# A change to a kernel

A Trainium2 kernel in raw Bass. Each change is traced through the code before it is run; then its result is given, and at the end why.

## The inputs

From the reference program:

~~~python
D_MODEL = 1024
BATCH = 1
SEQ = 256
DEPTH = 2
HEAD_DIM = 64
N_HEAD_SLOTS = D_MODEL // HEAD_DIM
MIX_WIDTH = N_HEAD_SLOTS * HEAD_DIM
HEADS_PER_MIXER = N_HEAD_SLOTS // 2
KV_HEADS = 2
GROUP = HEADS_PER_MIXER // KV_HEADS
HQ = HEADS_PER_MIXER * HEAD_DIM
KVW = KV_HEADS * HEAD_DIM
Q_BLOCK = 128
NSA_CMP_LEN = 32
NSA_CMP_STRIDE = 16
NSA_SEL_LEN = 64
NSA_SEL_TOP = 8
NSA_WINDOW = 512
NSA_FORCE = 1e4
SWA_WINDOW = 128
MOBA_BLOCK = 256
MOBA_TOP = 3
MOBA_Q_CHUNK = 32
REL_BUCKETS = 32
REL_MAX_DIST = 128
D_FF = ((8 * D_MODEL // 3 + 255) // 256) * 256
RMS_EPS = 1e-6
NEG = -1e30
AB_WIDTH = HQ + 6 * KVW + 3 * HEADS_PER_MIXER + HQ + 2 * KVW
CD_WIDTH = HQ + 2 * KVW + 3 * HQ
N_EVEN = (DEPTH + 1) // 2
N_ODD = DEPTH // 2
DEPTH_2 = 1
MIX_WIDTH_2 = D_MODEL
ATTN_WIDTH = MIX_WIDTH_2 // 2
N_Q_HEADS = ATTN_WIDTH // HEAD_DIM
N_KV_HEADS = 2
KV_WIDTH = N_KV_HEADS * HEAD_DIM
TOK_WIDTH = MIX_WIDTH_2 - ATTN_WIDTH
N_TOK_HEADS = TOK_WIDTH // HEAD_DIM
CHUNK = 128
def setup_inputs(seed=0):
    out = dict(first_inputs(seed))
    for name, value in second_inputs(seed + 1).items():
        if name != "x":
            out[name + "_2"] = value
    return out
def setup_inputs(seed=0):
    import zlib
    import numpy as np
    out = dict(_drawn_inputs(seed))
    spreads = {}
    factors = {'swa_sinks': 8.0,
     'b_ada_2': 5.744,
     'g_norm1_2': 5.083,
     'g_q_2': 8.0,
     'g_k_2': 8.0,
     'g_tok_v_2': 8.0,
     'b_s_2': 8.0,
     'g_attn_out_2': 7.397,
     'g_tok_out_2': 7.247,
     'g_norm2_2': 5.274,
     'b_conv_2': 8.0}
    for name, (base, spread) in spreads.items():
        noise = np.random.default_rng([zlib.crc32(name.encode()), seed]).standard_normal(out[name].shape)
        drawn = base * np.exp(spread * noise) if base else spread * noise
        out[name] = __import__('jax').numpy.asarray(drawn.astype(out[name].dtype))
    for name, factor in factors.items():
        out[name] = (out[name] * factor).astype(out[name].dtype)
    return out
~~~

## The kernel

This version passes the check below. Parts that the changes do not touch are left out, as marked.

~~~python
import math
from contextlib import ExitStack
import numpy as np
import concourse.bass as bass
from concourse import mybir
F32 = mybir.dt.float32
F32R = mybir.dt.float32r
ALU = mybir.AluOpType
ACT = mybir.ActivationFunctionType
AX = mybir.AxisListType.X
P = 128
D = 1024
KT = D // P
S = 256
QT = S // P
HD = 64
H = 8
G = 2
FF = 2816
FT = FF // P
REL = 32
NCMP, CLEN, CSTR = 15, 32, 16
# ... lines 23 to 25 left out
COPIES = 16
# ... lines 27 to 49 left out
for _name, _n in (("c", KT), ("modb", 6 * 24), ("normw", 11 * KT), ("sinks", H),
                  ("wga", KT * 24), ("pe", CLEN), ("gout", 8), ("gqk", 2),
# ... lines 52 to 60 left out
JOBS = [job for n, job in enumerate(MODS) if n not in ON_TENSOR]
JOBS_END = {"start": len(JOBS)}
for _name, _parts in (("ab", ((1, SCALE), (1, SHIFT), (0, GATE))),
# ... lines 64 to 70 left out
    JOBS_END[_name] = len(JOBS)
# ... lines 72 to 77 left out
def shape_constants():
# ... lines 79 to 99 left out
    ang_r = (t // 64).astype(np.float32)[:, None] * inv[None]
    ang_c = (t % 64).astype(np.float32)[:, None] * inv[None]
    ang = np.concatenate([ang_r, ang_r, ang_c, ang_c] * 2, -1).T
    put("cos", np.cos(ang))
    put("sin", np.sin(ang))
    tri = np.where(i[:, None] < i[None, :], 0.0, -BIG)
    put("stickmask", np.concatenate([tri, np.zeros((P, P)), tri], 1))
    q = np.arange(S)
    n = np.arange(16)
    dist = q[:, None] - (CSTR * n + CLEN - 1)[None]
    ok = (dist >= 0) & (n < NCMP)[None]
    put("rowvalid", ok.any(1).astype(np.float32).reshape(QT, P).T)
    sel = np.zeros((NCMP, P), np.float32)
    for h in range(H):
        for m in range(NCMP):
            sel[m, h * 16 + m] = 1.0
    put("select", sel)
    put("headmask", (i[:, None] // 16 == np.arange(H)[None]).astype(np.float32))
    far = 255 - np.arange(512)
    rel = np.zeros((REL + 2, 768), np.float32)
    rel[rel_bucket(far), np.arange(512)] = -1.0
    rel[REL, 0:512] = far < 0
    rel[REL + 1, 0:512] = far >= 128
    return c, rel
class Count:
    def __init__(self, sem):
        self.sem, self.n, self.i, self.per = sem, 0, None, 0
    def inc(self, ins):
        ins.then_inc(self.sem, 1)
        self.n += 1
        return ins
    def now(self):
        return self.n if self.i is None else self.i * self.per + self.n
    def enter(self, i, per):
        self.i, self.per, self.first = i, per, self.n
    def leave(self, turns):
        assert self.n - self.first == self.per, (self.n - self.first, self.per)
        self.n = self.first + turns * self.per
        self.i = None
def build_program(nc, A):
    with ExitStack() as ctx:
        def sb(name, shape, dt=F32):
            return ctx.enter_context(nc.sbuf_tensor(name, shape, dt))
        def sem(name):
            return ctx.enter_context(nc.semaphore(name))
        x = sb("x", [P, KT, S])
        hH = sb("hH", [P, KT, HW], F32R)
        hL = sb("hL", [P, KT, HW], F32R)
        raw = sb("raw", [P, RING, UW])
        wH = sb("wH", [P, RING, UW], F32R)
        wL = sb("wL", [P, RING, UW], F32R)
        modbuf = sb("modbuf", [P, 4, D])
        crow = sb("crow", [P, 2, D])
        proj = sb("proj", [P, 13, S])
        cw_values = [t.rearrange("p (l e) -> p l e", e=HD)
                     for t in (proj[:, 9:13, :].rearrange("p a s -> p (a s)"), modbuf[:, 3, :])]
        vt = sb("vt", [P, QT, 5, P])
        strips = sb("strips", [P, 8, S, 2])
# ... lines 158 to 164 stand in the diff
        sq = sb("sq", [P, 2, 512])
        lnms = sb("lnms", [P, S])
        rstd = sb("rstd", [P, S])
        aH = sb("aH", [P, 4, S], F32R)
        aL = sb("aL", [P, 4, S], F32R)
        gwH = sb("gwH", [P, KT, 24], F32R)
        gwL = sb("gwL", [P, KT, 24], F32R)
        con = sb("con", [P, CONST_COLS])
        par = sb("par", [P, PARAM_COLS])
        mv = sb("mv", [P, 6, KT])
        sc1 = sb("sc1", [P, 6, KT])
        gw1 = sb("gw1", [P, 6, KT])
        epst = sb("epst", [P, 1])
        nm = sb("nm", [P, 48, QT])
        sm = sb("sm", [P, 48, QT])
        rg = sb("rg", [P, H, QT])
        gt = sb("gt", [P, QT, 24])
        nsink = sb("nsink", [P, H])
        qgain = sb("qgain", [P, 1])
        sinkx = sb("sinkx", [P, H, QT])
        kc = sb("kc", [P, G, 16])
        vcs = sb("vcs", [16, P])
        cm = sb("cm", [P, 3, 16])
        small = sb("small", [P, 64])
        ucol = sb("ucol", [P, 2])
        fcol = sb("fcol", [P, 2, 2])
        qln = sb("qln", [P, 4, 4])
        qrs = sb("qrs", [P, 4, 4])
        bank = [ctx.enter_context(nc.psum_tensor(f"bank{i}", [P, 512], F32)) for i in range(8)]
        def const(name, rows=P):
            at, n = CONST[name]
            return con[0:rows, at:at + n]
        def param(name, rows=P):
            at, n = PARAM[name]
            return par[0:rows, at:at + n]
        def strip(n, cols=slice(0, S)):
            return strips[:, n // 2, cols, n % 2]
        ident, ones = const("ident"), const("ones")
        normw = param("normw").rearrange("p (n k) -> p n k", k=KT)
        modb = param("modb").rearrange("p (m j) -> p m j", j=24)
        cvec = param("c")
        conv = param("conv").rearrange("p (t c) -> p t c", c=8)
        xfl = x[:, :, :].rearrange("p k s -> p (k s)")
        ttf = tt.rearrange("p k s -> p (k s)")
        rel = strips[0:REL + 2, 0:2, :, :].rearrange("p a s j -> p (a s j)")[:, 0:768]
        par_landed = sem("par_landed")
        con_landed = sem("con_landed")
        x_landed = [sem(f"x_landed{i}") for i in range(2)]
        rel_landed = sem("rel_landed")
        cs_ready = sem("cs_ready")
        raw_full = [sem(f"raw_full{i}") for i in range(RING)]
        hi_ready = [sem(f"hi_ready{i}") for i in range(3)]
        lo_ready = [sem(f"lo_ready{i}") for i in range(3)]
        unit_used = [sem(f"unit_used{i}") for i in range(3)]
        mod_full = [sem(f"mod_full{i}") for i in range(2)]
        job_full = [sem(f"job_full{i}") for i in range(4)]
        start_full = [sem(f"start_full{i}") for i in range(16)]
        mod_used = sem("mod_used")
        c_landed = sem("c_landed")
        shift_psum = sem("shift_psum")
        kc_zero = sem("kc_zero")
        cw_landed = sem("cw_landed")
        cwv_landed = sem("cwv_landed")
        table_half = sem("table_half")
        table_out = sem("table_out")
        strips_landed = [sem(f"strips_landed{half}") for half in range(2)]
# ... lines 231 to 247 left out
        h_ready = sem("h_ready")
# ... lines 249 to 342 left out
        def ab_jobs(s):
            return min(JOBS_END["ab"], JOBS_END["start"] + 2 + 22 * (s + 1) // 14)
# ... lines 345 to 403 left out
        stick_sp = [otok[:, n, 512:896] for n in range(2)]
# ... lines 405 to 412 left out
        def cd_jobs(e):
            return JOBS_END["f0"] + min(2 * e // 3 if e < 18 else e - 7, 2 * KT)
# ... lines 415 to 419 left out
        strips_flat = strips[:, :, :, :].rearrange("p a s j -> p (a s j)")
# ... lines 421 to 432 left out
        def job_value(d):
            if d < JOBS_END["ab"]:
                return 16 * ((d - JOBS_END["start"]) // 2 + 1)
            return 16 * ((d - JOBS_END["ab"]) // 4 + 1)
        def job_buffer(d):
            if d < JOBS_END["start"]:
                q = ON_VECTOR[d]
                return start_slots[q], start_full[q], 16
            if d < JOBS_END["ab"]:
                n = (d - JOBS_END["start"]) % 2
                return modbuf[:, n, :], mod_full[n], job_value(d)
            n = (d - JOBS_END["ab"]) % 4
# ... lines 445 to 473 left out
        def wait_mods(eng, m, *parts):
            eng.wait_ge(mod_used, max(JOBS_DONE[m, part] for part in parts))
        block = ctx.enter_context(nc.Block())
        @block.sync
        def _(sp):
            def load_unit(p):
                if p >= N_UNITS:
                    return
                c = p % 3
                slot = p % RING
                if p >= 2 * RING:
                    sp.wait_ge(lo_ready[c], split_count(p - RING))
                else:
                    sp.wait_ge(mod_used, raw_freed[slot])
                sp.dma_start(raw[:, slot, :], A["weights"][p]).then_inc(raw_full[slot], 16)
            def load_job(d):
                if d >= JOBS_END["ab"] + 4:
                    sp.wait_ge(mod_used, d - 3)
                elif d >= JOBS_END["start"] + 2:
                    sp.wait_ge(mod_used, d - 1)
                elif d == JOBS_END["start"]:
                    sp.wait_ge(mod_used, ON_VECTOR.index(RING) + 1)
                else:
                    sp.wait_ge(unit_used[0], 2)
                dst, landed, _ = job_buffer(d)
                sp.dma_start(dst, A["mods"][d + len(ON_TENSOR)]).then_inc(landed, 16)
            def load_start_job(q):
                if 11 <= q < 15:
                    sp.wait_ge(mod_used, q - 8)
                sp.dma_start(start_slots[q], A["mods"][q]).then_inc(start_full[q], 16)
            def load_start_unit(e):
                sp.dma_start(start_units[e], A["weights"][e]).then_inc(unit_full[e], 16)
            class Cursor:
                job = JOBS_END["start"]
            def jobs_upto(n):
                while Cursor.job < n:
                    load_job(Cursor.job)
                    Cursor.job += 1
            sp.dma_start(crow[0:1, 1, :], A["c"][0:1, :]).then_inc(c_landed, 16)
            for half in range(2):
                ks = slice(half * KT // 2, (half + 1) * KT // 2)
                sp.dma_start(x[:, ks, :], A["xT"][:, ks, :]).then_inc(x_landed[half], 16)
            sp.dma_start(par[:, 0:PARAM_FIRST], A["params"][:, 0:PARAM_FIRST]).then_inc(par_landed, 16)
            sp.dma_start(rel, A["rel"]).then_inc(rel_landed, 16)
            load_start_job(0)
            load_start_job(1)
            load_start_unit(0)
            load_start_unit(1)
            load_start_job(2)
            load_start_job(3)
            load_start_job(15)
            for e in range(2, 6):
                load_start_unit(e)
            for q in range(4, 15):
                load_start_job(q)
            load_unit(6)
            sp.dma_start(par[:, PARAM_FIRST:PARAM_LATE], A["params"][:, PARAM_FIRST:PARAM_LATE]).then_inc(par_landed, 16)
            sp.dma_start(con[:, 0:CONST_FIRST], A["consts"][:, 0:CONST_FIRST]).then_inc(con_landed, 16)
# ... lines 532 to 549 stand in the diff
                load_unit(p)
            jobs_upto(JOBS_END["start"] + 5)
            load_unit(13)
            for s in range(AB_STEPS):
                if s == 6:
                    sp.dma_start(con[:, CONST_FIRST:], A["consts"][:, CONST_FIRST:]).then_inc(con_landed, 16)
                    sp.dma_start(par[:, PARAM_LATE:], A["params"][:, PARAM_LATE:]).then_inc(par_landed, 16)
                for e in AB_FILL[s]:
                    load_unit(e + RING)
                jobs_upto(ab_jobs(s))
            def ffn(phase):
                base = BASE[phase]
                d0 = JOBS_END["sb"] if phase == "f2" else JOBS_END[phase] - 5 * KT
                assert Cursor.job == d0
                for p in range(6, 10):
                    load_unit(base + p)
                jobs_upto(Cursor.job + jobs_of(phase, 0))
                load_unit(base + 10)
                load_unit(base + 11)
                for t in range(FT):
                    if t + 1 < FT:
                        jobs_upto(Cursor.job + jobs_of(phase, t + 1))
                    p = next_units(base, t) + RING
                    load_unit(p)
                    load_unit(p + 1)
                    if t >= 2:
                        load_unit(p + 2)
                    if phase == "f0" and t == 8:
                        sp.dma_start(crow[:, 1, :], bass.AP(A["c"].tensor, D, [[0, P], [1, D]])).then_inc(c_landed, 16)
            ffn("f0")
            for e in range(4, CD_UNITS):
                load_unit(BASE["cd"] + e + RING)
                jobs_upto(cd_jobs(e))
            ffn("f1")
            for e in range(4, SB_UNITS):
                load_unit(BASE["sb"] + e + RING)
                jobs_upto(JOBS_END["f1"] + min(KT, 2 * e // 3))
                if e == 4:
                    sp.dma_start(wst, A["w_s"]).then_inc(wst_landed, 16)
            ffn("f2")
            for b in range(4):
                sp.wait_ge(out_ready, b + 1)
                sp.dma_start(A["out"][:, 2 * b:2 * b + 2, :], tt[:, 2 * b:2 * b + 2, :]).then_inc(out_stored, 16)
            sp.wait_ge(out_stored, 64)
        @block.gpsimd
        def _(pool):
            nc.gpsimd.memset(warm, 1.0).then_inc(warm_ready, 1)
            nc.gpsimd.memset(kc[:, :, :], 0.0).then_inc(kc_zero, 1)
            nc.gpsimd.memset(epst[:, :], EPS).then_inc(eps_ready, 1)
            pool.wait_ge(rstd_ready, 1)
            nc.gpsimd.memset(cs, BIG).then_inc(cs_ready, 1)
            pool.wait_ge(table_out, 16)
            pool.wait_ge(mod_used, 11)
            pool.wait_ge(shift_psum, 1)
            for half in range(2):
                if half == 1:
                    pool.wait_ge(misc_taken, misc["cscore"] + 1)
                for a in (0, 4, 1, 5, 2, 6, 3, 7):
                    diag = bass.AP(A["table"].tensor, 4 * half * 1024 + 2 * (P - 1 - a),
                                   [[8 * 1024 - 2 * 8, COPIES], [1024, 4], [1, 2 * S]])
                    pool.dma_start(strips[a:P:8, 4 * half:4 * half + 4].rearrange("p a s j -> p a (s j)"),
                                   diag).then_inc(strips_landed[half], 16)
        @block.scalar
        def _(act):
# ... lines 614 to 645 left out
            def norm_a(a):
                n = NORMS.index(f"A{a}")
# ... lines 648 to 650 left out
            def first_row(k):
                act.wait_ge(xr_ready, k // 2 + 1)
                act.wait_ge(mod_used, ON_VECTOR.index(2 * k) + 1)
                if 2 * k + 1 in ON_TENSOR:
                    act.wait_ge(shift_psum, ON_TENSOR.index(2 * k + 1) + 1)
# ... lines 656 to 674 left out
            def raw_a(a, base):
                n = NORMS.index(f"A{a}")
# ... lines 677 to 792 left out
            for k in range(1, 7):
                first_row(k)
                first_high(k)
                if k == 4:
                    act.wait_ge(table_half, 1)
                    act.wait_ge(misc_taken, misc["table"] + 1)
                    act.dma_start(A["table"], pt[:, :, :].rearrange("p a b -> p (a b)")).then_inc(table_out, 16)
# ... lines 800 to 998 left out
            for q in range(QT):
                link(nc.scalar.activation(sn[:, q, :], otok[:, q, 0:512], ACT.Square,
# ... lines 1001 to 1028 left out
        def _(dve):
# ... lines 1030 to 1065 left out
            def jobs_upto(n):
                while lo.job < n:
                    do_job(lo.job)
                    lo.job += 1
# ... lines 1070 to 1077 left out
            def raw_low(a, k):
                dve.wait_ge(hH_ready, KT * a + k + 1)
                V.scalar_tensor_tensor(out=hL[:, k, 0:S], in0=x[:, k, :], scalar=sc1[:, a, k:k + 1],
                                       in1=hH[:, k, 0:S].bitcast(F32), op0=ALU.mult, op1=ALU.subtract).then_inc(h_ready, 1)
            def norm_a(a):
                n = NORMS.index(f"A{a}")
# ... lines 1084 to 1094 left out
            def norm_b(i, m, a, base):
# ... lines 1096 to 1118 left out
                for b in (2, 3):
                    add_pair(NORMS.index(f"A{a}"), b)
# ... lines 1121 to 1169 left out
            def take_o(j, a0, col, signal=None):
                dve.wait_ge(pv_done, a0 + H)
                for q in range(QT):
                    dst = otok[:, q, col:col + 512].rearrange("p (h d) -> p h d", d=HD)
# ... lines 1174 to 1184 left out
            def ffn(phase, m):
                base = BASE[phase]
                g0 = TILE0[phase]
                def job(n, t):
                    if n < jobs_of(phase, t):
                        jobs_upto(lo.job + 1)
                def step(t):
                    nxt = next_units(base, t)
                    dve.wait_ge(col_ready, g0 + t + 1)
                    if t == 0:
                        dve.wait_ge(rstd_ready, NORMS.index(f"A{m}") + 1)
# ... lines 1196 to 1233 left out
                        V.tensor_tensor(sn[:, t % 2, S:2 * S], sn[:, t % 2, 0:S], pr[:, t % 2, S:2 * S],
                                        ALU.mult).then_inc(af_ready, 1)
                        if nxt + 1 < N_UNITS:
                            split_low(nxt + 1)
                    dve.wait_ge(aH_ready, g0 + t + 1)
                    V.tensor_tensor(aL[:, t % 2, :], sn[:, t % 2, S:2 * S], aH[:, t % 2, :].bitcast(F32),
                                    ALU.subtract).then_inc(aL_ready, 1)
                    if phase != "f2":
                        split_low(nxt + 1)
                        job(1, t)
                        if t >= 2:
                            split_low(nxt + 2)
                for t in range(FT):
                    step(t)
                lo.at = base + 3 * FT + 4
                if phase != "f2":
                    split_upto(base + 3 * FT + 5)
            for half in range(2):
                dve.wait_ge(crow_psum, half + 1)
                V.tensor_copy(crow[:, 0, half * 512:(half + 1) * 512], bank[(3, 5)[half]][:, :]).then_inc(crow_ready, 1)
                add_pair(0, half)
            dve.wait_ge(par_landed, 16)
            link(V.tensor_scalar(nsink[:, :], param("sinks"), -1.0, None, ALU.mult))
            nw = normw[:, 0:8, :].rearrange("p (m n) k -> p m n k", n=2)
            V.scalar_tensor_tensor(out=sc1[:, 0:4, :], in0=modb[:, 0:4, KT:2 * KT], scalar=1.0, in1=nw[:, :, 0],
                                   op0=ALU.add, op1=ALU.mult)
            V.scalar_tensor_tensor(out=sc1[:, 4:6, :], in0=modb[:, 4:6, KT:2 * KT], scalar=1.0, in1=normw[:, 8:10, :],
                                   op0=ALU.add, op1=ALU.mult)
            V.tensor_tensor(gw1[:, 0:4, :], modb[:, 0:4, 2 * KT:24], nw[:, :, 1], ALU.mult)
            V.tensor_copy(gw1[:, 4:6, :], modb[:, 4:6, 2 * KT:24])
            link(V.tensor_copy(mv[:, :, :], modb[:, :, 0:KT]))
            def first_norm(b):
                V.tensor_tensor(tt[:, 2 * b:2 * b + 2, :], x[:, 2 * b:2 * b + 2, :],
                                bcast(rstd[:, :].unsqueeze(1), [P, 2, S]), ALU.mult).then_inc(xr_ready, 1)
            def first_low(k):
                dve.wait_ge(hH_ready, k + 1)
                V.tensor_tensor(hL[:, k, 0:S], tt[:, k, :], hH[:, k, 0:S].bitcast(F32),
                                ALU.subtract).then_inc(h_ready, 1)
            add_pair(0, 2)
            add_pair(0, 3)
            jobs_upto(1)
            dve.wait_ge(rstd_ready, 1)
            first_norm(0)
            jobs_upto(2)
            first_norm(1)
            jobs_upto(3)
            first_norm(2)
            first_norm(3)
            jobs_upto(4)
            first_low(0)
            first_low(1)
            jobs_upto(JOBS_END["start"])
            for k in range(2, 6):
                first_low(k)
            split_upto(7)
            first_low(6)
            first_low(7)
            dve.wait_ge(gw_ready, 1)
# ... lines 1292 to 1297 stand in the diff
            def compressed_input(e, n):
                dve.wait_ge(proj_done, e + 1)
                base_ap = proj[:, e, :]
                win = bass.AP(base_ap.tensor, base_ap.offset, [list(base_ap.ap[0]), [1, CLEN], [CSTR, NCMP]])
                V.tensor_tensor(pt[:, n, :].rearrange("p (l n) -> p l n", n=16)[:, :, 0:NCMP], win,
                                bcast(param("pe").unsqueeze(2), [P, CLEN, NCMP]), ALU.add).then_inc(kpe_ready, 1)
            def ab_neg(b):
                h, dst = ab_head(b), ab_neg_tile(b)
                which, first = (h, 3e38) if b < 16 else (8 + h, nsink[:, h:h + 1])
                if b == 16:
                    dve.wait_ge(strips_landed[1], 16 * (P // COPIES))
                dve.wait_ge(scores_psum, b + 1)
                if b >= 4:
                    dve.wait_ge(prob_ready, b - 3)
                bk = ab_score_bank(b)
                V.tensor_tensor_reduce(dst[:, 0:P], bk[:, 0:P], strip(which, slice(P, S)), 1.0, first,
                                       ALU.add, ALU.min, nm[:, b, 0:1])
                V.tensor_tensor_reduce(dst[:, P:3 * P], bk[:, P:3 * P], strip(which), 1.0, first,
                                       ALU.add, ALU.min, nm[:, b, 1:2]).then_inc(neg_ready, 1)
            def ab_weigh(s):
                t, sums = ab_heads(s)[0], sm[:, 2 * s:2 * s + 2, :]
                if s < 8:
                    dve.wait_ge(prob_ready, 2 * s + 2)
                    link(V.reciprocal(sums, sums))
                    gates = gt[:, :, :].rearrange("p q (g t j) -> p t j g q", g=G, j=3)[:, t, 1 + s % 2]
                    ins = V.tensor_tensor(sums, sums, gates, ALU.mult)
                else:
                    dve.wait_ge(sink_exp, 2 * (s - 8) + 2)
                    sink = sinkx[:, :, :].rearrange("p (g t) q -> p t g q", g=G)[:, t]
                    link(V.tensor_tensor(sums, sums, sink, ALU.add))
                    ins = V.reciprocal(sums, sums)
                ins.then_inc(weights_ready, 1)
                dve.wait_ge(weights_ready, s + 1)
                for b in (2 * s, 2 * s + 1):
                    p = ab_prob_tile(b)[:, P:3 * P]
                    V.tensor_scalar(p, p, sm[:, b, 1:2], None, ALU.mult).then_inc(weighed, 1)
            def ab_features_low(f):
                dve.wait_ge(fT_high, f + 1)
                high, low = (aH[:, f, :], aL[:, f, :]) if f < 4 else (hH[:, f - 4, 0:S], hL[:, f - 4, 0:S])
                V.tensor_tensor(low, ab_o_bank(f)[:, 0:S], high.bitcast(F32), ALU.subtract).then_inc(fT_ready, 1)
            dve.wait_ge(table_out, 16)
            dve.wait_ge(par_landed, 32)
            compressed_input(0, 0)
# ... lines 1341 to 1347 stand in the diff
                if 1 <= s <= 12:
                    ab_weigh(s - 1)
                    jobs_upto(ab_jobs(s - 1))
                for f in range(8):
                    if AB_FT_STEP[f] == s - 1:
                        ab_features_low(f)
                if s < 12:
                    ab_neg(2 * s)
                    ab_neg(2 * s + 1)
                if s == 0:
                    compressed_input(1, 1)
                if s == 1:
                    take("cmpk")
                    dve.wait_ge(kc_zero, 1)
                    link(V.tensor_copy(kc[0:HD, 0, 0:NCMP], bank[7][0:HD, 0:NCMP]))
                    taken(V.tensor_copy(kc[HD:P, 1, 0:NCMP], bank[6][HD:P, 0:NCMP]))
                if s == 2:
                    take("cmpv")
                    link(V.tensor_copy(vcs[0:NCMP, 0:HD], bank[7][0:NCMP, 0:HD]))
                    taken(V.tensor_copy(vcs[0:NCMP, HD:P], bank[6][0:NCMP, 0:HD]))
                split_upto(ab_split(s))
                if s == 2:
                    take("vrep")
                    rep = bank[7][:, 0:P].rearrange("p (g d) -> p g d", g=G)
                    for t in range(4):
                        hm = bcast(const("headmask").rearrange("p (g t) -> p t g", g=G)[:, t].unsqueeze(2), [P, G, HD])
                        ins = V.tensor_tensor(vcb(t).rearrange("p (g d) -> p g d", g=G), rep, hm, ALU.mult)
                    taken(ins)
                if s == 3:
                    take("cscore")
                    dve.wait_ge(cs_ready, 1)
                    for q in range(QT):
                        n = (7, NCMP)[q]
                        dst = cs[:, q * P:(q + 1) * P].rearrange("p (g t n) -> p g t n", g=G, n=16)[:, :, :, 0:n]
                        src = bank[7][:, q * P:(q + 1) * P].rearrange("p (t g n) -> p g t n", g=G, n=16)[:, :, :, 0:n]
                        at = (1 - q) * P + CLEN - 1
                        for g in range(G):
                            bias = strips[:, 2 * g:2 * g + 2, at:S:CSTR, :].rearrange("p a n j -> p a j n")
                            ins = V.tensor_tensor(dst[:, g].rearrange("p (a j) n -> p a j n", j=2),
                                                  src[:, g].rearrange("p (a j) n -> p a j n", j=2), bias, ALU.add)
                        taken(ins) if q == QT - 1 else link(ins)
                    dve.wait_ge(misc_taken, misc["cscore"] + 1)
                    s3 = cs.rearrange("p (r n) -> p r n", n=16)
                    link(V.tensor_reduce(cm[:, 0, :], s3, AX, ALU.min))
                    V.tensor_tensor(s3, s3, bcast(cm[:, 0, :].unsqueeze(2), [P, 16, 16]),
                                    ALU.subtract).then_inc(cmp_sub, 1)
                if s == 4:
                    dve.wait_ge(cmp_exp, 1)
                    p3 = cp.rearrange("p (r n) -> p r n", n=16)
                    link(V.tensor_reduce(cm[:, 1, :], p3, AX, ALU.add))
                    link(V.reciprocal(cm[:, 2, :], cm[:, 1, :]))
                    link(V.tensor_tensor(rg[:, :, :], cm[:, 2, :].rearrange("p (q h) -> p h q", q=QT),
                                         bcast(const("rowvalid").unsqueeze(1), [P, H, QT]), ALU.mult))
                    link(V.tensor_tensor(rg[:, :, :], rg[:, :, :],
                                         gt[:, :, :].rearrange("p q (h j) -> p j h q", j=3)[:, 0], ALU.mult))
                    for q in range(QT):
                        pq = cp[:, q * P:(q + 1) * P].rearrange("p (h n) -> p h n", n=16)
                        last = V.tensor_tensor(pq, pq, bcast(rg[:, :, q:q + 1], [P, H, 16]), ALU.mult)
                    last.then_inc(cmp_weighed, 1)
                jobs_upto(min(ab_jobs(s), ab_jobs(s - 1) + 1) if 1 <= s <= 11 else ab_jobs(s))
# ... lines 1408 to 1423 left out
            for e in range(18):
# ... lines 1425 to 1435 left out
                jobs_upto(cd_jobs(e))
# ... lines 1437 to 1460 left out
            V.tensor_copy(otok[:, 0, 512:1024], bank[2][:, :])
            V.tensor_copy(otok[:, 1, 512:1024], bank[3][:, :]).then_inc(otok_ready, 1)
            oT_low(0)
            for e in range(18, CD_UNITS):
                split_upto(base + e + 5)
                jobs_upto(cd_jobs(e))
# ... lines 1467 to 1535 left out
            for e in range(8):
# ... lines 1537 to 1551 left out
                jobs_upto(JOBS_END["f1"] + 2 * e // 3)
# ... lines 1553 to 1589 left out
            for q in range(QT):
                ins = V.tensor_tensor(otok[:, q, 0:512].rearrange("p (h d) -> p h d", d=HD),
# ... lines 1592 to 1594 left out
            jobs_upto(JOBS_END["sb"] - 2)
            dve.wait_ge(an_in, 1)
            for q in range(QT):
                V.tensor_scalar(otok[:, q, 0:512], otok[:, q, 0:512], small[:, 52 + q:53 + q], None,
                                ALU.mult).then_inc(an_out, 1)
            jobs_upto(JOBS_END["sb"] - 1)
# ... lines 1601 to 1609 left out
            jobs_upto(JOBS_END["sb"])
# ... lines 1611 to 1633 left out
        def _(pe):
# ... lines 1635 to 1673 left out
            def first_pair(p0, outs, a, width):
                n = NORMS.index(f"A{a}")
# ... lines 1676 to 1678 left out
                for k in range(KT):
                    pe.wait_ge(h_ready, KT * a + k + 1)
# ... lines 1681 to 1751 left out
            def turn_otok(phase_n):
                pe.wait_ge(otok_ready, phase_n)
                for b in range(4):
                    for n in range(2):
                        for q in range(QT):
                            f = 2 * b + n
                            last = nc.tensor.transpose(bank[4 + b][:, n * S + q * P:n * S + (q + 1) * P],
                                                       otok[:, q, f * P:(f + 1) * P], ident)
# ... lines 1760 to 1763 left out
            def ffn(phase, a):
                base = BASE[phase]
                g0 = TILE0[phase]
                def gate_up(t, i=None):
# ... lines 1768 to 1771 left out
                    for n, bk in enumerate(gu_banks(phase, t)):
                        p = gate_unit(base, t) + n
                        unit_ready(p, i)
                        if t == 1 and n == 1:
                            pe.wait_ge(rstd_ready, NORMS.index(f"A{a}") + 1)
# ... lines 1777 to 1816 left out
            def shift_product(q):
# ... lines 1818 to 1822 left out
                last.then_inc(shift_psum, 1)
# ... lines 1824 to 1827 left out
                last = mm(proj_bank("ab", e)[:, 0:S], start_units[e][:, k * P:(k + 1) * P], tt[:, k, :],
                          start=(k == 0), stop=(k == KT - 1), skip_group_check=True)
                if k == KT - 1:
                    last.then_inc(unit_used[e], 1)
            def first_values(k):
                if k == 0:
                    for e in range(3, 6):
                        pe.wait_ge(unit_full[e], 16)
                cols = slice(k * P, (k + 1) * P)
                for q in range(QT):
                    out = bank[q][:, 0:384].rearrange("p (c n) -> p c n", c=3)
                    row = tt[:, k, q * P:(q + 1) * P]
                    if q == 0 or k < KT - 1:
                        last = mm(out, row, start_values[:, :, cols], start=(k == 0), stop=(k == KT - 1),
                                  skip_group_check=True)
                        if k == KT - 1:
                            last.then_inc(v_psum, 1)
                    else:
                        for c in range(3):
                            mm(out[:, c], row, start_values[:, c, cols], start=False, stop=True,
                               skip_group_check=True).then_inc(unit_used[c], 1)
            pe.wait_ge(warm_ready, 1)
            def keep_warm(bk, n):
                for _ in range(n):
                    mm(bk[:, 384:512], warm, warm, start=True, stop=True, skip_group_check=True)
            keep_warm(bank[0], 5)
            pe.wait_ge(c_landed, 16)
            for half in range(2):
                mm(bank[(3, 5)[half]][:, :], warm[0:1, :], crow[0:1, 1, half * 512:(half + 1) * 512], start=True, stop=True,
                   skip_group_check=True).then_inc(crow_psum, 1)
            norm_sums("A0")
            pe.wait_ge(rel_landed, 16)
            for half in range(2):
                out = bank[(2, 7)[half]][:, :].rearrange("p (n j) -> p n j", j=2)
                for j in range(2):
                    last = mm(out[:, :, j], rel[:, 512 + j * P:512 + (j + 1) * P], rel[:, half * S:(half + 1) * S], start=True, stop=True,
                              skip_group_check=True)
            last.then_inc(misc_psum, 1)
            keep_warm(bank[0], 4)
            pe.wait_ge(par_landed, 16)
            for e in range(2):
                first_columns(e, 0)
            keep_warm(bank[0], 4)
            pe.wait_ge(rstd_ready, 1)
            shift_product(15)
            for e in range(2):
                first_columns(e, 1)
            for k in range(2):
                first_columns(2, k)
            for k in range(2):
                first_values(k)
            misc_free("gates")
            keep_warm(bank[2], 3)
            for k in range(2, KT):
                for e in range(3):
                    first_columns(e, k)
                first_values(k)
            def compress(name, n):
# ... lines 1886 to 1892 stand in the diff
                for l in range(CLEN):
                    for g in range(G):
                        r = slice(g * HD, (g + 1) * HD)
                        w = cw[r, l, :] if n == 0 else cw_values[2 * l // CLEN][r, l % (CLEN // 2), :]
                        x_ = win[r, l, 0:NCMP]
                        if n == 0:
                            last = mm(bank[7 - g][r, 0:NCMP], w, x_, start=(l == 0), stop=(l == CLEN - 1),
                                      skip_group_check=True)
                        else:
                            last = mm(bank[7 - g][0:NCMP, 0:HD], x_, w, start=(l == 0), stop=(l == CLEN - 1),
                                      skip_group_check=True)
                last.then_inc(misc_psum, 1)
            def ab_project(e):
                n = AB_NUMBER[e]
                if n >= 2:
                    pe.wait_ge(proj_done, n - 1)
                unit_ready(e)
                slot = e % RING
                H3 = wH[:, slot, :].rearrange("p (k n) -> p k n", k=KT)
                L3 = wL[:, slot, :].rearrange("p (k n) -> p k n", k=KT)
                for k in range(KT):
                    if e == RING:
                        pe.wait_ge(h_ready, k + 1)
                    last = three(proj_bank("ab", e)[:, 0:S], H3[:, k], L3[:, k], hH[:, k, 0:S], hL[:, k, 0:S], k == 0,
                                 k == KT - 1)
                last.then_inc(unit_used[e % 3], 1)
            def ab_scores(s):
                t, qt, kt, _ = ab_heads(s)
                pe.wait_ge(proj_done, AB_NUMBER[{5: 7, 9: 12}[qt - t] + t] + 1)
                if s == 0:
                    pe.wait_ge(vab_ready, 2)
                else:
                    pe.wait_ge(neg_ready, 2 * s)
                rows = [slice(i * HD, (i + 1) * HD) for i in range(2)]
                for i in range(2):
                    mm(ab_score_bank(2 * s + i)[:, 0:P], proj[rows[i], qt, 0:P], proj[rows[i], kt, 0:P], start=True,
                       stop=True, skip_group_check=True)
                for i in range(2):
                    mm(ab_score_bank(2 * s + i)[:, P:3 * P], proj[rows[i], qt, P:2 * P], proj[rows[i], kt, :], start=True,
                       stop=True, skip_group_check=True).then_inc(scores_psum, 1)
            def ab_turn(b):
                pe.wait_ge(weighed_first, b + 1)
                pe.wait_ge(weighed, b + 1)
                if b == 16:
                    pe.wait_ge(fT_ready, 3)
                elif b >= 2:
                    pe.wait_ge(pt_ready, b - 1 if b < 16 else b)
                for n in range(3):
                    last = nc.tensor.transpose(ab_turn_bank(b)[:, n * P:(n + 1) * P], ab_prob_tile(b)[:, n * P:(n + 1) * P],
                                               ident)
                last.then_inc(pt_psum, 1)
            def ab_pv(s):
                t, _, _, vcol = ab_heads(s)
                f = t if s < 8 else 4 + t
                first = s >= 8 or s % 2 == 0
                o = ab_o_bank(f)
                pe.wait_ge(pt_ready, 2 * s + 2)
# ... lines 1950 to 2230 left out
            for i in range(4):
                if i == 2:
                    pe.wait_ge(an_out, 2)
                    for b in range(2):
                        for n in range(2):
                            for q in range(QT):
                                f = 2 * b + n
                                last = nc.tensor.transpose(bank[4 + b][:, n * S + q * P:n * S + (q + 1) * P],
                                                           otok[:, q, f * P:(f + 1) * P], ident)
# ... lines 2240 to 2245 left out
def kernel(**inputs):
# ... lines 2247 to 2279 left out
    p = columns(p, w, 768 + r(512))
    p = columns(p, w, 512 + r(P))
    p = columns(p, w, paired[0:P])
    p = columns(p, w, 640 + r(P))
    p = columns(p, w, paired[P:])
    w = a["w_out_2"][0]
    units[p:p + 4] = w[512:].reshape(4, P, D)
    for b in range(4):
        units[p + 4 + b] = w[:512, 256 * b:256 * (b + 1)].reshape(4, P, 256).transpose(1, 0, 2).reshape(P, UW)
    for name, wi, wo in (("f0", a["ffn_w_in"][0], a["ffn_w_out"][0]), ("f1", a["ffn_w_in"][1], a["ffn_w_out"][1]),
                         ("f2", a["w_up_2"][0], a["w_down_2"][0])):
        for t in range(FT):
            at = BASE[name] + (2 * t if t < 2 else 3 * t - 2)
            columns(at, wi, t * P + r(P))
            columns(at + 1, wi, FF + t * P + r(P))
            units[BASE[name] + (3 * t + 6 if t < FT - 2 else 2 * FT + t)] = wo[t * P:(t + 1) * P]
    def tiles(v):
        return v.reshape(-1, P).T
    params = np.zeros((P, PARAM_COLS), np.float32)
    def put(name, v, rows=P, at=0):
        c0 = PARAM[name][0] + at
        params[:rows, c0:c0 + v.shape[1]] = v
    put("c", tiles(a["c"][0]))
    for m in range(4):
        put("modb", tiles(a["mod_b"][m // 2, m % 2]), at=24 * m)
    put("modb", tiles(a["b_ada_2"][0]), at=96)
    put("normw", tiles(a["norm_w"].reshape(-1)))
    put("normw", tiles(a["g_norm1_2"][0]), at=64)
    put("normw", tiles(a["g_norm2_2"][0]), at=72)
    put("normw", tiles(a["g_final_2"]), at=80)
    put("gout", tiles(a["g_attn_out_2"][0]))
    put("gout", tiles(a["g_tok_out_2"][0]), at=4)
    put("gqk", np.tile(a["g_q_2"][0], 2)[:, None])
    put("gqk", np.tile(a["g_k_2"][0], 2)[:, None], at=1)
    put("gtokv", np.tile(a["g_tok_v_2"], (P, 1)))
    put("sinks", np.tile(a["swa_sinks"], (P, 1)))
    put("pe", np.tile(a["nsa_cmp_pe"][0].T, (2, 1)))
    put("wga", wga.reshape(KT, P, 24).transpose(1, 0, 2).reshape(P, -1))
    cw = np.concatenate([a["w_conv_2"][0], a["b_conv_2"]], 0)
    cw = cw.reshape(4, 2, FT, P).transpose(3, 2, 1, 0)
    put("conv", cw.reshape(P, -1))
    bs = a["b_s_2"][0].reshape(4, 2, P)
    put("bs", np.repeat(bs.transpose(1, 0, 2), HD, 0).reshape(P, -1))
    matrices = [*a["mod_w"].reshape(4, D, MW), a["w_ada_2"][0][:, 0:MW], a["w_ada_2"][0][:, MW:]]
    mods = np.zeros((len(MODS), P, D), np.float32)
    for n, (m, j) in enumerate(MODS):
        cols = matrices[m][:, j * P:(j + 1) * P]
        mods[n] = cols.reshape(KT, P, P).transpose(1, 0, 2).reshape(P, D) if n in ON_TENSOR else cols.T
    consts, rel = shape_constants()
    heads_of = np.concatenate([a["rel_table"], np.full((1, 16), BIG, np.float32),
                               np.repeat(np.float32([[0.0, BIG]]), 8, 1)], 0).reshape(REL + 2, 8, 2)
    rel[:, 512:] = np.tile(heads_of.transpose(0, 2, 1)[:, :, None, :], (1, 1, COPIES, 1)).reshape(REL + 2, 2 * P)
    arrays = {
        "weights": units,
        "mods": mods,
        "c": np.stack([a["c"][0], a["c_2"][0]]),
        "params": params,
# ... lines 2337 to 2344 stand in the diff
    aps = {n: nc.dram_tensor(f"in_{n}", v.shape, F32, kind="ExternalInput").ap() for n, v in arrays.items()}
    aps["table"] = nc.dram_tensor("bias_table", (P, 1024), F32, kind="Internal").ap()
    aps["out"] = nc.dram_tensor("out_dram", (P, KT, S), F32, kind="ExternalOutput").ap()
    build_program(nc, aps)
    res = _run(nc, [{f"in_{n}": v for n, v in arrays.items()}], core_ids=[0])
    y = res.results[0]["out_dram"]
    return np.ascontiguousarray(y.transpose(1, 0, 2).reshape(D, S).T)[None]
~~~

## The check

Each version is built for the chip and then run in the instruction-level simulator with its race detector on. The run must end, and the outputs must be finite and agree with the reference within bounds. A version can fail by a data race, a semaphore race, a deadlock, NaN or inf, wrong values, a read of memory that it has not written, or a refusal by the build. The simulator fills memory that was never written with NaN and refuses most reads of bytes that still belong to an earlier tile.

## Change 1, to the kernel above

~~~diff
--- before.py
+++ after.py
@@ -158,7 +158,7 @@
         wst = strips[:, 0:2, :, :].rearrange("p a s j -> p (a s j)").rearrange("p (h c) -> p h c", h=H)
         otok = sb("otok", [P, QT, D])
         tt = otok[:, :, :].rearrange("p q (k s) -> p (q k) s", s=S)
-        cw = otok[:, :, :].rearrange("p q n -> p (q n)").rearrange("p (l e) -> p l e", e=HD)
+        cw = strips[:, 4:8, :, :].rearrange("p a s j -> p (a s j)").rearrange("p (l e) -> p l e", e=HD)
         sn = sb("sn", [P, 2, 512])
         pr = sb("pr", [P, 2, 512])
         pt = sb("pt", [P, 2, 512])
@@ -532,18 +532,16 @@
             load_unit(7)
             jobs_upto(JOBS_END["start"] + 1)
             load_unit(8)
+            sp.wait_ge(shift_psum, 1)
+            for n in range(2):
+                sp.dma_start(cw[:, n * CLEN // 2:(n + 1) * CLEN // 2],
+                             A["cmp_w"][0][:, n * CLEN // 2:(n + 1) * CLEN // 2]).then_inc(cw_landed, 16)
+            jobs_upto(JOBS_END["start"] + 2)
             load_unit(9)
-            jobs_upto(JOBS_END["start"] + 2)
-            sp.wait_ge(strips_landed[0], 16 * (P // COPIES))
-            sp.wait_ge(h_ready, KT)
             sp.wait_ge(unit_used[2], 2)
-            for g in range(G):
-                sp.dma_start(cw[g * HD:(g + 1) * HD], A["cmp_w"][0]).then_inc(cw_landed, 16)
+            for n in range(2):
+                sp.dma_start(cw_values[n], A["cmp_w"][1][:, n * CLEN // 2:(n + 1) * CLEN // 2]).then_inc(cwv_landed, 16)
             jobs_upto(JOBS_END["start"] + 3)
-            for n in range(2):
-                for g in range(G):
-                    sp.dma_start(cw_values[n][g * HD:(g + 1) * HD],
-                                 A["cmp_w"][1][:, n * CLEN // 2:(n + 1) * CLEN // 2]).then_inc(cwv_landed, 16)
             load_unit(10)
             jobs_upto(JOBS_END["start"] + 4)
             for p in range(11, 13):
@@ -1292,6 +1290,7 @@
             V.tensor_tensor(gwL[:, :, :].rearrange("p k n -> p (k n)"), param("wga"),
                             gwH[:, :, :].rearrange("p k n -> p (k n)").bitcast(F32), ALU.subtract).then_inc(gw_ready, 1)
             split_upto(8)
+            jobs_upto(JOBS_END["start"] + 2)
             take("gates")
             taken(V.tensor_copy(gates_f, bank[7][0:24, 0:S]))
             split_upto(9)
@@ -1341,7 +1340,6 @@
             dve.wait_ge(misc_taken, misc["gatesT"] + 1)
             link(V.tensor_scalar(small[:, 0:48], small[:, 0:48], 1.0, None, ALU.add))
             link(V.reciprocal(gt[:, :, :].rearrange("p q n -> p (q n)"), small[:, 0:48]))
-            jobs_upto(JOBS_END["start"] + 2)
             dve.wait_ge(con_landed, 16)
             dve.wait_ge(strips_landed[0], 16 * (P // COPIES))
             for s in range(AB_STEPS):
@@ -1886,7 +1884,7 @@
                 if n == 0:
                     pe.wait_ge(cw_landed, 32)
                 else:
-                    pe.wait_ge(cwv_landed, 64)
+                    pe.wait_ge(cwv_landed, 32)
                 pe.wait_ge(kpe_ready, n + 1)
                 misc_free(name)
                 win = pt[:, n, :].rearrange("p (l n) -> p l n", n=16)
@@ -2337,8 +2335,8 @@
         "consts": consts,
         "rel": rel,
         "xT": np.ascontiguousarray(a["x"][0].T.reshape(KT, P, S).transpose(1, 0, 2)),
-        "cmp_w": np.ascontiguousarray(np.stack([a["nsa_cmp_wk"][0].transpose(1, 0, 2),
-                                                a["nsa_cmp_wv"][0].transpose(1, 0, 2)])),
+        "cmp_w": np.tile(np.stack([a["nsa_cmp_wk"][0].transpose(1, 0, 2),
+                                   a["nsa_cmp_wv"][0].transpose(1, 0, 2)]), (1, G, 1, 1)),
         "w_s": np.ascontiguousarray(a["w_s_2"][0].transpose(2, 0, 1)),
     }
     nc = _bacc.Bacc("TRN2", target_bir_lowering=False, num_devices=1)
~~~

### Trace

1. Hunks in order.
 - `cw` moves from `otok` to `strips[:, 4:8]`.
 - The SP queue now waits `shift_psum` 1 and loads `cw` as two [P,16,64] DMAs before `jobs_upto(start+2)`. The waits on `strips_landed[0]` and `h_ready` KT go. `cw_values` loads as two DMAs before `jobs_upto(start+3)`.
 - DVE `jobs_upto(start+2)` moves from after `gatesT` to before `take("gates")`.
 - The PE wait on `cwv_landed` drops from 64 to 32.
 - The host array `cmp_w` is tiled by G on its row axis.

2. Shape of the new `cw`. `strips` is [P,8,S,2], so 4:8 covers 4·256·2 = 2048 floats, and `(l e)` with e=64 gives l=32. This matches `cw[r, l, :]` for l 0 to 31 with rows 0:64 and 64:128. No allocation is added.

3. Host array. The transposed weights are indexed (d, l, e), so the stack is (2,64,32,64) and `np.tile(..., (1, G, 1, 1))` makes (2,128,32,64), rows 64 to 127 repeating rows 0 to 63. The old code loaded the same 64 rows at `g * HD`. With n=0, `n * CLEN // 2` is 0 and the end is 16; with n=1 they are 16 and 32. The values in each partition are unchanged. `cw_values[n]` is 1024 floats as [16,64] for either half, and PE's `cw_values[2 * l // CLEN]` picks 0 for l<16 and 1 from l=16.

4. Counts. `cw` issues two DMAs of +16, total 32, and PE waits 32. `cw_values` issues two, total 32, and PE now waits 32. The Trainium skill's DMA page says only the full increment means that data landed; each wait asks for the whole total of all DMAs on its semaphore, so no partial mix can satisfy it.

5. Does the `cw` DMA overwrite a live tenant of `strips[:, 4:8]`? `rel` is in `strips[0:REL+2, 0:2]`, 1024 floats, disjoint. Start slots may be there: pool waits `mod_used` 11 and `shift_psum` 1 before writing strips. The definition of `start_slots` is left out. SP now waits `shift_psum` 1 itself. For `mod_used`, SP has passed `load_unit(8)`, which waits `raw_freed[slot]`.

6. How large is that value? PE's first streamed unit has `e == RING`, and units 0 to 5 are start units, so RING is 6 and unit 8 uses slot 2. `load_start_job` for q 11 to 14 waits `mod_used` q−8, that is 3 to 6. This fits reuse of the slots of jobs 2 to 5, raw slots 2 to 5. Then raw slot 2 is free only after job 11, at `mod_used` 12, above the pool's 11. `raw_freed` itself is left out, so this is an inference, but the printed waits agree with it. No `unit_used` wait guards pool's strips writes, so nothing printed points to a start unit in the strips.

7. Later writers of the same bytes. Pool writes half 1 after `misc_taken` reaches `misc["cscore"] + 1`. DVE takes `cmpk` at s=1 and `cscore` at s=3. `take("cmpk")` follows PE's `last.then_inc(misc_psum, 1)`, which follows every matmul reading `cw`. The Trainium skill's TensorE page states that matmuls complete in program order, so the last one's increment covers them all. Half 1 therefore starts after `cw` is finished with.

8. Does anyone read half 1 as strips too early? `ab_neg` for b<16 uses strip h<8, hence `strips[:, 0:4]`; at b=16 it waits `strips_landed[1]`. The `cscore` bias reads `2*g:2*g+2`, g 0 and 1, again 0:4. Those bytes belong to half 0, waited on before the AB loop.

9. The removed waits. `h_ready` KT kept the old `cw` off `tt`, which DVE reads in `first_low`; `cw` no longer touches `otok`. Half 0 is still waited on by DVE before the AB loop. Did either also guard `cw_values`? Its targets are `proj[:, 9:13]` and `modbuf[:, 3]`. `load_job(start+1)` into `modbuf[:, 1]` waits `unit_used[0]` 2, which suggests value units 3 to 5 occupy modbuf 1 to 3, unit 5 in modbuf 3. SP still waits `unit_used[2]` 2, which first_values posts for c=2 on its last product. In-order PE completion puts all earlier start-unit reads before it. Start jobs up to 10 are covered by step 6, and `load_unit(9)` precedes the load as well. The old `mod_used` start+1 wait inside `jobs_upto(start+3)` concerned modbuf 0, since (start+2) maps to n=0.

10. Deadlock through the moved DVE job? DVE stops before `take("gates")` for jobs start and start+1. SP loads start after `mod_used` index(6)+1, and start+1 after `load_unit(8)`, `shift_psum` 1 and `unit_used[0]` 2. PE reaches the latter through `first_columns` and `first_values`, ahead of the gates product; `misc_free("gates")` needs only the earlier table take. The inputs of those products are `tt`, filled by `first_norm`, and start units. Nothing there needs the gates copy, so DVE proceeds.

11. The next SP wait in the cycle: `load_job(start+2)` needs `mod_used` start+1, which the moved DVE call supplies. `split_upto(8)` precedes that call, and units 6 to 8 are issued earlier on SP. `split_upto(9)` follows it, and `load_unit(9)` comes right after job start+1 with a start-job threshold. PE's `compress` needs both loads, and SP issues them without waiting on `compress`. No loop closes; the old waits on strips and `h_ready` only shorten the chain by leaving.

12. Effects of doing the two jobs earlier. The `mod_used` order is unchanged, start then start+1. The scratch of `do_job` is left out; the call still runs on DVE after all start jobs and before `compressed_input(0, 0)` writes `pt`. Nothing printed shows a new overlap.

13. Weighing. The riskiest new access is the `cw` write into `strips[:, 4:8]`, closed in front by `sp.wait_ge(shift_psum, 1)` with the `load_unit(8)` threshold, and behind by pool's `misc["cscore"] + 1`. The residue is the unseen slot map. The forecast is that the check passes, with a data race as the likeliest alternative.

Verdict before the run: it passes the check (chance of passing: 82 in 100).

### Result

The version passed the check.

## Why change 1 passed

A near version failed with a data race:

~~~text
RaceCondition: Single-core race (core 0)
WRITE(strips) without proper synchronization with prior op READ(strips) which is PE instruction #26, but this WRITE is only synchronized with PE instructions through #15. The current op is SDMA packets on HWDGE queue of SP (qSPDynamicHW) engines 0,1,2,3,4,5,6,7,8,9,10,11,12,13,14,15 (#34 on engine 0).
Prior Instruction I-5207 :  PE Matmult wait:S[start_full15]>=16 out=[dt.float32@bank6_set+256:[[512, 128], [1, 64]]] in=[dt.float32@par_set:[[1234, 128], [0, 64]], dt.float32@strips_set+3072:[[4096, 128], [1, 128]]] start_tensor_calc=True stop_tensor_calc=False tile_size=(128, 128) tile_position=(0, 0) 
[cut]
~~~

From that version to this one:

~~~diff
--- before.py
+++ after.py
@@ -533,4 +533,5 @@
             jobs_upto(JOBS_END["start"] + 1)
             load_unit(8)
+            sp.wait_ge(shift_psum, 1)
             for n in range(2):
                 sp.dma_start(cw[:, n * CLEN // 2:(n + 1) * CLEN // 2],
~~~

The riskiest access is the early load of `cw` into its new home, `strips[:, 4:8, :, :]`. A row of `strips` is 4096 floats, so `cw` covers floats 2048 to 4095.

The near version differs only by lacking `sp.wait_ge(shift_psum, 1)` before those DMAs. Its message names the earlier tenant: a PE matmul that waits `start_full15` and reads 128 columns from `strips_set+3072`. Its row step of 4096 equals the row in elements, so those columns lie inside `cw`. They fall in the second half, so the clashing write is likely the DMA with n=1. The reader is likely in `shift_product(15)`. SP was ordered with PE only through #15, while the reader is #26.

The added wait closes this. `shift_product` ends in `last.then_inc(shift_psum, 1)`, and the Trainium skill's TensorE page says matmuls complete in program order, so one increment covers all the reads of that job. The deciding rule, that a DMA must be ordered after an engine's last read of the bytes it overwrites, comes from the message.

The pool's strip writes carry the same `shift_psum` wait. The old `cw` lay in `otok`, behind `strips_landed[0]`, which those pool writes raise.

On a chip. No chip run of this version is shown, and a pass in the simulator leaves that open.

The trace in hindsight. Step 5 decided it: it asked whether start slots lie under the new `cw` and pointed to SP's own wait on `shift_psum` 1; step 13 named that line. The near run confirms the tenant that step 5 could only suppose. Step 12 is wrong in one word: the old `jobs_upto(JOBS_END["start"] + 2)` stood after `compressed_input(0, 0)`, so the call does not "still" run before it but only does so since the change. 

Steps 5, 6, 9, 10 and 12 leaned on left-out lines: the maps of `start_slots` and start units, `raw_freed`, `misc_free` and the scratch of `do_job`. The pass settles, for the simulator, that the `mod_used` side of the `cw` load, the target of `cw_values`, and the DVE call moved before `take("gates")` neither race nor deadlock.

To carry over. When a DMA target moves into a buffer that earlier held start-up operands, find each engine's last read of those bytes and check that the issuing queue waits for a semaphore raised by that read or by something ordered after it. The waits of another queue that refills the same buffer show which ones matter.
